# A change to a kernel

A Trainium2 kernel in raw Bass. Each change is traced through the code before it is run; then its result is given, and at the end why.

## The inputs

From the reference program:

~~~python
D_MODEL = 1024
BATCH = 1
SEQ = 2048
DEPTH = 1
MIX_WIDTH = D_MODEL
RET_WIDTH = MIX_WIDTH // 2
CONV_WIDTH = MIX_WIDTH - RET_WIDTH
RET_HEADS = 4
RET_HEAD_DIM = RET_WIDTH // RET_HEADS
CHUNK = 128
CONV_KERNEL = 31
MEM_LEN = 256
XATTN_HEADS = 4
XATTN_HEAD_DIM = D_MODEL // XATTN_HEADS
D_FF = 4 * D_MODEL
ROPE_THETA = 10000.0
EPS = 1e-6
IN_COLS = 4 * RET_WIDTH + 2 * CONV_WIDTH
kernel_name = "hybrid_retention_conformer_xattn_block"
_drawn_inputs = setup_inputs
def setup_inputs(seed: int = 0) -> dict:
    key = jax.random.key(seed)
    ks = jax.random.split(key, 24)
    f32 = jnp.float32
    def nrm(k, shape, scale):
        return jax.random.normal(k, shape, f32) * scale
    def gain(k, shape):
        return 1.0 + 0.05 * jax.random.normal(k, shape, f32)
    g0 = 1.0 - 2.0 ** (-5.0 - np.arange(RET_HEADS, dtype=np.float32))
    base_logit = jnp.asarray(np.log(g0) - np.log1p(-g0), f32)
    return {
        "x": jax.random.normal(ks[0], (BATCH, SEQ, D_MODEL), f32),
        "mem": jax.random.normal(ks[1], (BATCH, MEM_LEN, D_MODEL), f32),
        "positions": jnp.broadcast_to(jnp.arange(SEQ, dtype=jnp.int32), (BATCH, SEQ)),
        "mix_norm_w": gain(ks[2], (DEPTH, D_MODEL)),
        "w_in": nrm(ks[3], (DEPTH, D_MODEL, IN_COLS), D_MODEL ** -0.5),
        "ret_decay_f": base_logit[None] + 0.1 * jax.random.normal(ks[4], (DEPTH, RET_HEADS), f32),
        "ret_decay_b": base_logit[None] + 0.1 * jax.random.normal(ks[5], (DEPTH, RET_HEADS), f32),
        "ret_gn_w": gain(ks[6], (DEPTH, RET_WIDTH)),
        "ret_gn_b": nrm(ks[7], (DEPTH, RET_WIDTH), 0.02),
        "conv_w": nrm(ks[8], (DEPTH, CONV_KERNEL, 1, CONV_WIDTH), CONV_KERNEL ** -0.5),
        "conv_b": nrm(ks[9], (DEPTH, CONV_WIDTH), 0.02),
        "conv_ln_w": gain(ks[10], (DEPTH, CONV_WIDTH)),
        "conv_ln_b": nrm(ks[11], (DEPTH, CONV_WIDTH), 0.02),
        "w_out": nrm(ks[12], (DEPTH, MIX_WIDTH, D_MODEL), MIX_WIDTH ** -0.5),
        "xattn_norm_w": gain(ks[13], (DEPTH, D_MODEL)),
        "mem_norm_w": gain(ks[14], (DEPTH, D_MODEL)),
        "w_xq": nrm(ks[15], (DEPTH, D_MODEL, D_MODEL), D_MODEL ** -0.5),
        "w_xkv": nrm(ks[16], (DEPTH, D_MODEL, 2 * D_MODEL), D_MODEL ** -0.5),
        "w_xo": nrm(ks[17], (DEPTH, D_MODEL, D_MODEL), D_MODEL ** -0.5),
        "mlp_norm_w": gain(ks[18], (DEPTH, D_MODEL)),
        "w_ff1": nrm(ks[19], (DEPTH, D_MODEL, D_FF), D_MODEL ** -0.5),
        "w_ff2": nrm(ks[20], (DEPTH, D_FF, D_MODEL), D_FF ** -0.5),
        "final_norm_w": gain(ks[21], (D_MODEL,)),
    }
def setup_inputs(seed=0):
    import zlib
    import numpy as np
    out = dict(_drawn_inputs(seed))
    spreads = {}
    factors = {'ret_gn_w': 2.829,
     'ret_gn_b': 7.245,
     'conv_b': 3.812,
     'conv_ln_b': 6.903,
     'xattn_norm_w': 8.0,
     'mem_norm_w': 8.0,
     'mlp_norm_w': 6.601}
    for name, (base, spread) in spreads.items():
        noise = np.random.default_rng([zlib.crc32(name.encode()), seed]).standard_normal(out[name].shape)
        drawn = base * np.exp(spread * noise) if base else spread * noise
        out[name] = __import__('jax').numpy.asarray(drawn.astype(out[name].dtype))
    for name, factor in factors.items():
        out[name] = (out[name] * factor).astype(out[name].dtype)
    return out
~~~

## The kernel

This version passes the check below. Parts that the changes do not touch are left out, as marked.

~~~python
from contextlib import ExitStack
import numpy as np
import concourse.bass as bass
from concourse import mybir
F32 = mybir.dt.float32
F32R = mybir.dt.float32r
I32 = mybir.dt.int32
ALU = mybir.AluOpType
ACT = mybir.ActivationFunctionType
AX = mybir.AxisListType
P = 128
ROPE_THETA = 10000.0
# ... lines 13 to 15 left out
def build(nc, x, mem, positions, mix_norm_w, w_in, ret_decay_f, ret_decay_b, ret_gn_w, ret_gn_b,
          conv_w, conv_b, conv_ln_w, conv_ln_b, w_out, xattn_norm_w, mem_norm_w,
          w_xq, w_xkv, w_xo, mlp_norm_w, w_ff1, w_ff2, final_norm_w, rope_freq, out):
    S, D = x.shape[1], x.shape[2]
    M = mem.shape[1]
    KT = D // P
    NC = 512
    NS = S // NC
    HALF = S // 2
# ... lines 25 to 27 left out
    CT = CW // P
    TAPS = conv_w.shape[1]
    PAD = TAPS // 2
    HEADS = ret_decay_f.shape[1]
    HD = R // HEADS
    CH = S // P
    XH = 4
    XHD = D // XH
    FF = w_ff1.shape[2]
    FG = FF // D
    KSCALE = float(HD) ** -0.5
# ... lines 39 to 52 stand in the diff
    BP = len(SPLIT)
    PB = GP // 4
    G_HALF0 = HEADS * GP
    G_XO = NH * KT
    G_FF = G_XO + NH * KT
    G_PER_HALF = G_FF + FG * 2 * NH * KT
    J_HALF0 = HEADS * BP
# ... lines 60 to 66 left out
    proj_d = nc.dram_tensor("proj_d", [16, P, S], F32).ap()
    conv_d = nc.dram_tensor("conv_d", [CT, P, S], F32).ap()
    y_d = nc.dram_tensor("y_d", [KT, P, S], F32).ap()
    wqk_d = nc.dram_tensor("wqk_d", [XH, 2, P, KT, M], F32).ap()
    vwo_d = nc.dram_tensor("vwo_d", [2, KT, P, D], F32).ap()
    tab_d = nc.dram_tensor("tab_d", [2, P, S], F32).ap()
    es = ExitStack()
    with es:
        def sem(name):
            return es.enter_context(nc.semaphore(name))
        def alloc(stack, name, shape, dt):
            return stack.enter_context(nc.sbuf_tensor(name, shape, dt))
        ident = alloc(es, "ident", [P, P], F32)
        mean_mat = alloc(es, "mean_mat", [P, P], F32)
        sel = alloc(es, "sel", [P, P], F32)
        vec = alloc(es, "vec", [P, 60], F32)
        taps = alloc(es, "taps", [P, TAPS * CT], F32)
        cols = alloc(es, "cols", [P, 8], F32)
        eps, freq, half_pi, io_c = cols[:, 0:1], cols[:, 1:2], cols[:, 2:3], cols[:, 3:5]
        dec = alloc(es, "dec", [P, 2, HEADS], F32)
        lg = alloc(es, "lg", [P, 6, 2, HEADS], F32)
        zeta = alloc(es, "zeta", [P, 2, HEADS], F32)
        gch = alloc(es, "gch", [P, 2, HEADS], F32)
        junk = alloc(es, "junk", [P, 8], F32)
        mx, nb, sm, ri = (alloc(es, n, [P, 8], F32) for n in ("mx", "nb", "sm", "ri"))
        rt, rtx, nrt = (alloc(es, n, [P, 8], F32) for n in ("rt", "rtx", "nrt"))
        alloc(es, "to_4096", [P, 16], F32)
        with ExitStack() as over:
            wraw = alloc(over, "wraw", [P, 2, KT, P], F32)
        wrr = alloc(es, "wrr", [P, 2, KT, P], F32R)
        whi = alloc(es, "whi", [P, 2, KT, P], F32R)
        wlo = alloc(es, "wlo", [P, 2, KT, P], F32R)
        V_MIX, V_MEM, V_XN, V_MLP, V_FIN, V_CB, V_LNW, V_LNB, V_GNW, V_GNB = 0, 8, 16, 24, 32, 40, 44, 48, 52, 56
        ps = es.enter_context(nc.psum_tensor("ps", [P, 8, NC], F32))
        with ExitStack() as s1:
            xhi = alloc(s1, "xhi", [P, KT, NS, NC], F32R)
            xlo = alloc(s1, "xlo", [P, KT, NS, NC], F32R)
            mhi = alloc(s1, "mhi", [P, KT, M], F32R)
            mlo = alloc(s1, "mlo", [P, KT, M], F32R)
            with ExitStack() as s0:
                xt = alloc(s0, "xt", [P, 2, 4, D], F32)
                memt = alloc(s0, "memt", [P, 2, D], F32)
# ... lines 109 to 114 stand in the diff
            with ExitStack() as over:
                pos_i = alloc(over, "pos_i", [P, NC], I32)
# ... lines 117 to 124 stand in the diff
                return alloc(s2, name, list(shape), dt)
            qb_, qsb, vb, gb = (b2(n) for n in ("q_in", "q_sw", "v_in", "g_in"))
            q_rot_b, k_rot_b, q_f, q_b = (b2(n) for n in ("q_rot", "k_rot", "q_f", "q_b"))
            k_tok, v_tok, v_f, v_b = (b2(n, (P, CH, P)) for n in ("k_tok", "v_tok", "v_f", "v_b"))
            sT = b2("sT", (P, CH, P))
            io_t = sT[:, 0:3, :]
            y_b = b2("y_b", (P, NS, NC))
            st_f = b2("st_f", (P, CH, P))
            dmask = b2("dmask", (P, HEADS, P))
            xi_f, xi_b = b2("xi_f", (P, HEADS, P)), b2("xi_b", (P, HEADS, P))
            rec = b2("rec", (P, NC))
            st_b = b2("st_b", (P, CH, P))
            io_s = b2("io_s", (P, 2, P))
            cos_t, sin_t = b2("cos_t"), b2("sin_t")
            kb_, ksb = b2("k_in"), b2("k_sw")
            sg = b2("sg", (P, NS, NC))
            w1 = b2("w1", (P, 2, NC))
            cv = b2("cv", (P, CT, NC))
            cv_w = b2("cv_w", (P, 2, NC))
            cv_r = b2("cv_r", (P, NC))
        with ExitStack() as s3:
            def b3(name, shape, dt=F32, stack=s3):
                return alloc(stack, name, list(shape), dt)
            with ExitStack() as over:
                y_stage = b3("y_stage", (P, KT, NH, NC), F32, over)
            bhi, ahi, alo = (b3(n, (P, KT, NH, NC), F32R) for n in ("bhi", "ahi", "alo"))
            with ExitStack() as over:
                zfin = b3("zfin", (P, KT, NH, NC), F32, over)
            blo = b3("blo", (P, KT, NH, NC), F32R)
            res = b3("res", (P, KT, NH, NC))
            with ExitStack() as over:
                xs = b3("xs", (P, 2, 8, P), F32, over)
            wb = b3("wb", (P, 2, KT, P), F32R)
            rows = b3("rows", (P, 2, D))
            rstd = b3("rstd", (P, NH, NC))
            sq = b3("sq", (P, 2, NC))
            ssq = b3("ssq", (P, NH, NC))
            z = b3("z", (P, 2, NC))
            pr = sq[:, :, :].rearrange("p u (t m) -> p u t m", t=2)
            Y_ORDER = [4, 5, 6, 7, 0, 1, 2, 3]
            REGION = ((wrr, wb), (whi, wlo))
# ... lines 166 to 170 left out
        w_hi = sem("w_hi")
        w_ready = sem("w_ready")
        mm_done = sem("mm_done")
# ... lines 174 to 181 left out
        conv_step, acc_st = sem("conv_step"), sem("acc_st")
        st_st = [sem(f"st_st{n}") for n in range(NS)]
        kv_hi = sem("kv_hi")
        wt_hi, o_mm, m_mm = sem("wt_hi"), sem("o_mm"), sem("m_mm")
# ... lines 186 to 193 left out
        def wait_alone(eng, which, value):
            eng.wait_ge(which, value)
            eng.sem_inc(passed, 1)
# ... lines 197 to 206 left out
        tab_in, tab, tab_sin, tab_st = (sem(n) for n in ("tab_in", "tab", "tab_sin", "tab_st"))
        dec_in, iot, dec_dve, dec_act = (sem(n) for n in ("dec_in", "iot", "dec_dve", "dec_act"))
        l_tab, dpos, dlin, zero_st = sem("l_tab"), sem("dpos"), sem("dlin"), sem("zero_st")
        p_qs, p_ks, p_qf = sem("p_qs"), sem("p_ks"), sem("p_qf")
        r_q, r_k, q_rot, k_rot = sem("r_q"), sem("r_k"), sem("q_rotd"), sem("k_rotd")
        kt_mm, vt_mm, kt_ev, vt_ev = sem("kt_mm"), sem("vt_mm"), sem("kt_ev"), sem("vt_ev")
        v2 = sem("v2")
# ... lines 214 to 235 left out
        def _(sp):
            def load_weights(j, slot, src):
                sp.wait_ge(w_ready, j + 1)
                sp.dma_start(wraw[:, slot, :, :], src.rearrange("(k p) m -> p k m", p=P)).then_inc(w_full[slot], 16)
            def load_x(n):
                for t in range(4):
                    at = n * NC + t * P
                    sp.dma_start(xt[:, n % 2, t, :], x[0, at:at + P, :]).then_inc(x_in[n % 2][t], 16)
            load_x(0)
            def columns(slot, src):
                sp.dma_start(wraw[:, slot, :, :], src.rearrange("(k p) m -> p k m", p=P)).then_inc(w_full[slot], 16)
# ... lines 247 to 253 stand in the diff
                columns(1, w_xkv[0, :, bass.ds((KT + 2 * c) * P, P)])
            def proj_loads(c):
                split_of(c, "V0")
                columns(1, in_cols(c, "a"))
                split_of(c, "b")
                columns(0, w_xkv[0, :, bass.ds((KT + 2 * c + 1) * P, P)])
# ... lines 260 to 281 stand in the diff
            load_x(1)
            first_values(0)
            sp.dma_start(freq[:, :], rope_freq).then_inc(tab_in, 16)
            sp.dma_start(dec[:, 0, :], ret_decay_f[0:1, :].to_broadcast([P, HEADS])).then_inc(dec_in, 16)
            sp.dma_start(dec[:, 1, :], ret_decay_b[0:1, :].to_broadcast([P, HEADS])).then_inc(dec_in, 16)
            sp.wait_ge(xt_mm, KT)
# ... lines 288 to 291 left out
            with sp.Fori(1, HEADS) as c:
                sp.wait_ge(mm_done, GP * (c - 1) + GI["T1"] + 2)
                columns(0, in_cols(c, "b"))
                split_of(c - 1, "g")
# ... lines 296 to 298 left out
            def load_k(h):
                sp.dma_start(kb_[:, :], proj_d[4 + h]).then_inc(l_k, 16)
                sp.dma_start(ksb[0:H2, :], proj_d[4 + h, H2:P]).then_inc(l_ks, 16)
                sp.dma_start(ksb[H2:P, :], proj_d[4 + h, 0:H2]).then_inc(l_ks, 16)
# ... lines 303 to 307 left out
                sp.dma_start(qsb[H2:P, :], proj_d[h, 0:H2]).then_inc(l_qs, 16)
            def load_g(h):
                sp.dma_start(gb[:, :], proj_d[12 + h]).then_inc(l_g, 16)
            def load_conv(n):
                sp.dma_start(cv[:, :, :], conv_chunk(conv_d, n)).then_inc(c_in, 16)
            def conv_chunk(d, n):
# ... lines 314 to 327 stand in the diff
            load_g(0)
            for n in range(NS):
                sp.wait_ge(st_st[n], 1 + 16 * 4 * HEADS)
            leave_phase(sp)
            sp.wait_ge(phase, 5 * 1)
            load_conv(0)
# ... lines 334 to 336 left out
            load_k(1)
# ... lines 338 to 341 left out
            for h in range(HEADS):
# ... lines 343 to 345 left out
                if h + 2 < HEADS:
                    sp.wait_ge(k_rot, h + 2)
                    load_k(h + 2)
# ... lines 349 to 361 left out
                sp.dma_start(y_d[h, :, n * NC:S], y_b[:, n:NS, :].rearrange("p a b -> p (a b)")).then_inc(y_st, 16)
# ... lines 363 to 370 left out
            for h in range(2):
# ... lines 372 to 394 left out
                sp.wait_ge(w_ready, J + KT + 2)
                sp.wait_ge(xr_mm, 16 * h + 16)
                load_keys(0)
                sp.wait_ge(mm_done, G + G_XO)
# ... lines 399 to 406 left out
                for i in range(2, KT // 2):
                    for s in range(2):
                        sp.wait_ge(mm_done, G + G_XO + 4 * (i - 2) + (4 if i == 2 else 2 * s + 2))
                        load_values(i, s)
                sp.wait_ge(mm_done, G + G_XO + 12)
                with sp.Fori(0, FG) as g:
                    with sp.Fori(0, KT // 2) as i:
                        for s in range(2):
                            load_weights(J + J_FF + 16 * g + 2 * i + s, s,
                                         w_ff1[0, :, bass.ds((KT * g + 2 * i + s) * P, P)])
                    with sp.Fori(0, KT // 2) as i:
                        for s in range(2):
                            load_weights(J + J_FF + 16 * g + KT + 2 * i + s, s,
                                         w_ff2[0, bass.ds(g * D, D), bass.ds((2 * i + s) * P, P)])
        @block.gpsimd
        def _(pool):
# ... lines 423 to 433 left out
            pool.memset(junk[:, 2:3], 0.0).then_inc(w_ready, 2)
            def split_weights(j, full, slot, used, which=mm_done):
                pool.wait_ge(w_full[slot], full)
                if used is not None:
                    wait_alone(pool, which, used)
                pool.tensor_scalar(whi[:, slot, :, :], wraw[:, slot, :, :], 1.0, 0.0, ALU.mult, ALU.add).then_inc(w_hi, 1)
                pool.wait_ge(w_hi, j + 1)
                pool.tensor_tensor(wlo[:, slot, :, :], wraw[:, slot, :, :], whi[:, slot, :, :],
                                   ALU.subtract).then_inc(w_ready, 1)
            def proj_split(c, name, used, which=mm_done):
                split_weights(BP * c + SPLIT[name], 16 * FILLS * c + 16 * NTH[name] + 16, SLOT[name], used, which)
            def done(c, item):
                return GP * c + GI[item] + 1
# ... lines 447 to 451 left out
            proj_split(0, "b", None)
            pool.wait_ge(x_rc, 2)
            pool.tensor_scalar(memt[:, 1, :], memt[:, 1, :], rx[:, 17:18], None, ALU.mult).then_inc(x_high, 1)
            scale_x(1, 3)
            proj_split(0, "V0", None)
            scale_x(2, 4)
            scale_x(3, 5)
            def proj_splits(c):
# ... lines 460 to 472 stand in the diff
                proj_split(c, "V0", done(c - 1, "g3"))
                proj_splits(c)
            leave_phase(pool)
            def swapped_k(h):
                pool.wait_ge(l_ks, 32 * h + 32)
                pool.tensor_tensor(ksb[:, :], ksb[:, :], sin_t[:, :], ALU.mult).then_inc(p_ks, 1)
            def swapped_q(h):
                pool.wait_ge(l_qs, 32 * h + 32)
                pool.tensor_tensor(qsb[:, :], qsb[:, :], sin_t[:, :], ALU.mult).then_inc(p_qs, 1)
            def decayed_q(h):
                pool.wait_ge(q_rot, h + 1)
                if not isinstance(h, int) or h:
                    pool.wait_ge(y_mm, 4 * h)
                for dst, xi in ((q_f, xi_f), (q_b, xi_b)):
                    pool.tensor_tensor(dst[:, :].rearrange("p (c q) -> p c q", q=P),
                                       q_rot_b[:, :].rearrange("p (c q) -> p c q", q=P),
                                       xi[:, bass.ds(h, 1), :].to_broadcast([P, CH, P]), ALU.mult).then_inc(p_qf, 1)
# ... lines 490 to 493 left out
            def gated(h):
                for i in range(4):
                    pool.wait_ge(gate, 4 * h + i + 1)
                    pool.wait_ge(y_aff, 4 * h + i + 1)
                    dst = y_stage[:, HEADS - 1, i, :] if isinstance(h, int) and h == HEADS - 1 and i < NH else y_b[:, i, :]
# ... lines 499 to 503 left out
            pool.wait_ge(l_tab, 32)
            swapped_k(0)
            pool.wait_ge(mm_done, G_HALF0)
            pool.wait_ge(bank_free, G_HALF0 + G0)
# ... lines 508 to 518 left out
            pool.tensor_tensor(qsb[:, :], qsb[:, :], sin_t[:, :], ALU.mult).then_inc(p_qs, 1)
# ... lines 520 to 522 left out
            for s in range(2):
                split_weights(J_HALF0 + s, 16 * FILLS * HEADS + 16, s, G_HALF0)
# ... lines 525 to 557 left out
        def _(pe):
            def gemm(bank, slot, hi, lo, n, before=None, order=range(KT), block=None, whi=whi, wlo=wlo):
                o = ps[:, bank, 0:n]
                if block is not None:
                    pe.wait_ge(w_hi, block + 1)
                for k in order:
                    if before is not None:
                        before(k)
                    nc.tensor.matmul(o, whi[:, slot, k, :], hi(k), start=(k == order[0]), stop=False)
                    nc.tensor.matmul(o, whi[:, slot, k, :], lo(k), start=False, stop=False)
                if block is not None:
                    pe.wait_ge(w_ready, block + 3)
                for k in order:
                    last = nc.tensor.matmul(o, wlo[:, slot, k, :], hi(k), start=False, stop=(k == order[-1]))
                last.then_inc(mm_done, 1)
# ... lines 573 to 577 left out
            pe.transpose(ps[:, 5, 0:TAPS * CT], trow[0:TAPS * CT, :],
                         ident[0:TAPS * CT, 0:TAPS * CT]).then_inc(vec_mm, 1)
# ... lines 580 to 597 left out
            def flat(w, slot):
                return w[:, slot, :, :].rearrange("p k m -> p (k m)")
            def projections(c):
                def bank_taken(g):
                    if not isinstance(c, int) or g >= 4:
                        pe.wait_ge(proj_free[g % 4], PB * c + g // 4)
                def columns(name, n):
                    g = GI[f"{name}{n}"]
                    bank_taken(g)
                    gemm(g % 4, SLOT[name], lambda k: xhi[:, k, n, :], lambda k: xlo[:, k, n, :], NC,
                         block=BP * c + SPLIT[name] if n == 0 else None)
                def memory(name):
                    g = GI[name]
                    bank_taken(g)
                    gemm(g % 4, SLOT[name], lambda k: mhi[:, k, :], lambda k: mlo[:, k, :], M, block=BP * c + SPLIT[name])
# ... lines 613 to 629 stand in the diff
                    pe.wait_ge(w_full[slot], 16 * FILLS * c + 16 * NTH[f"Q{r}"] + 16)
                    for half in range(2):
                        bank_taken(g + half)
                        for k in range(4):
                            tr = pe.transpose(ps[:, (g + half) % 4, k * P:(k + 1) * P], wraw[:, slot, 4 * half + k, :], ident[:, :])
                        tr.then_inc(mm_done, 1)
                def keys_in(r):
                    slot, first, last = SLOT[f"Q{r}"], r == 0, r == 1
                    bank_left(pe, c, f"T{r}", 1)
                    bank_left(pe, c, f"K{r}")
                    kh, kl = khl[:, r, 0, :], khl[:, r, 1, :]
                    for k in range(KT):
                        if r == 0 and k % 2 == 0:
                            pe.wait_ge(pre_lo, 1 + 8 * c + k // 2 + 1)
                        high, low = (flat(w, slot)[:, k * P:(k + 1) * P] for w in (whi, wlo))
                        o = ps[:, 4 + k // 2, (k % 2) * M:(k % 2 + 1) * M]
                        nc.tensor.matmul(o, high, kh, start=first and k % 2 == 0, stop=False)
                        nc.tensor.matmul(o, high, kl, start=False, stop=False)
                        mm = nc.tensor.matmul(o, low, kh, start=False, stop=last and k % 2 == 1)
                    mm.then_inc(m_mm, 1)
                for item in ORDER:
                    kind, n = item[0], int(item[1])
                    if isinstance(c, int):
                        if item == "b0":
                            turn_x(0, 0, 2)
                            pe.wait_ge(xt_free, KT)
                        elif item == "b1":
# ... lines 657 to 664 left out
                    elif kind == "O":
# ... lines 666 to 670 left out
                    else:
                        columns(kind, n)
# ... lines 673 to 676 left out
            def key_tokens(h):
                pe.wait_ge(k_rot, h + 1)
                for i in range(4):
                    for c in range(4):
                        cc = 4 * i + c
                        last = pe.transpose(ps[:, 4 + i, c * P:(c + 1) * P], k_rot_b[:, cc * P:(cc + 1) * P], ident[:, :])
                    last.then_inc(kt_mm, 1)
            def value_tokens(h):
                pe.wait_ge(l_v, 16 * h + 16)
                for i in range(4):
                    pe.wait_ge(kt_ev, 4 * h + i + 1)
                    for c in range(4):
                        cc = 4 * i + c
                        last = pe.transpose(ps[:, 4 + i, c * P:(c + 1) * P], vb[:, cc * P:(cc + 1) * P], ident[:, :])
                    last.then_inc(vt_mm, 1)
            def core(h):
                pe.wait_ge(v2, 2 * h + 1)
# ... lines 694 to 696 left out
                for i in range(4):
                    for c in range(4):
                        cc = 4 * i + c
                        last = pe.matmul(ps[:, i, c * P:(c + 1) * P], k_tok[:, cc, :], v_f[:, cc, :], start=True, stop=True)
                    last.then_inc(kvf_mm, 1)
                pe.wait_ge(v2, 2 * h + 2)
                if not isinstance(h, int) or h:
                    pe.wait_ge(y_mul, 1 + 4 * h)
                for i in reversed(range(4)):
                    for c in range(4):
                        cc = 4 * i + c
                        last = pe.matmul(ps[:, 4 + i, c * P:(c + 1) * P], k_tok[:, cc, :], v_b[:, cc, :], start=True, stop=True)
                    last.then_inc(kvb_mm, 1)
                pe.wait_ge(q_rot, h + 1)
                pe.wait_ge(f_scan, 15 * h + 15)
                for i in range(4):
                    for c in range(4):
                        cc = 4 * i + c
                        last = pe.matmul(ps[:, i, c * P:(c + 1) * P], k_rot_b[:, cc * P:(cc + 1) * P],
                                         q_rot_b[:, cc * P:(cc + 1) * P], start=True, stop=True)
                    last.then_inc(s_mm, 1)
                pe.wait_ge(b_scan, 15 * h + 15)
                pe.wait_ge(p_qf, 2 * h + 2)
                for i in range(4):
                    pe.wait_ge(s_ev, 4 * h + i + 1)
                    for c in range(4):
# ... lines 723 to 726 left out
                        last = pe.matmul(o, st_b[:, cc, :], q_b[:, cc * P:(cc + 1) * P], start=False, stop=True)
                    last.then_inc(y_mm, 1)
# ... lines 729 to 731 left out
            def norms(h):
                pe.wait_ge(c_in, 16 * h + 16)
                pe.wait_ge(cen, 4 * h + 4)
                for c in range(CT):
                    last = pe.matmul(ps[:, 1, :], mean_mat[:, :], cv[:, c, :], start=(c == 0), stop=(c == CT - 1))
                last.then_inc(c_me, 1)
# ... lines 738 to 766 left out
            for h in range(2):
# ... lines 768 to 799 left out
                def scores(U):
                    hh, u = U // 4, U % 4
                    n = u // 2
                    high, low = (w[:, :, :, :].rearrange("p s k m -> p (s k m)") for w in REGION[hh % 2])
# ... lines 804 to 810 left out
                    for t in range(2):
                        o = ps[:, 4 + U % 2, t * M:(t + 1) * M]
                        tt = 2 * (u % 2) + t
                        for k in range(KT):
# ... lines 815 to 819 left out
                            last = pe.matmul(o, b, high[:, k * M:(k + 1) * M], start=False, stop=(k == KT - 1))
                    last.then_inc(sc_mm, 1)
                def turn_probs(U):
                    pe.wait_ge(p_nrm, 2 * (16 * h + U) + 2)
                    pe.wait_ge(pt_lo, 16 * h + U + 1)
                    for m in range(2):
                        for t in range(2):
                            last = pe.transpose(ps[:, 6 + U % 2, (2 * m + t) * P:(2 * m + t + 1) * P],
                                                pr[:, U % 2, t, m * P:(m + 1) * P], ident[:, :])
                    last.then_inc(pt_mm, 1)
                def token_sums():
                    pe.wait_ge(ss_done, 2 + Q_PER_HALF * h + 16)
                    pe.wait_ge(xr_cp, 16 * h + 16)
                    for n in range(NH):
                        for t in range(4):
                            last = pe.matmul(ps[:, 7, 4 * n + t:4 * n + t + 1], ssq[:, n, t * P:(t + 1) * P],
                                             mean_mat[:, 0:1], start=True, stop=True)
                    last.then_inc(n_mm, 2)
# ... lines 838 to 842 left out
                def out_product(i, idx):
# ... lines 844 to 847 left out
                    high, low = REGION[i % 2]
                    gemm(idx, s, lambda k: ahi[:, k, n, :], lambda k: alo[:, k, n, :], NC,
                         (lambda k: pe.wait_ge(pt_lo, 16 * h + 4 * (k // 2) + 4 + 2 * n)) if i == 0 and s == 0 else None,
                         whi=high, wlo=low)
# ... lines 852 to 881 left out
                for n in range(NH):
                    pe.wait_ge(zf, 16 * h + (16 if h == 0 else 8 * n + 8))
                    for t in range(4):
# ... lines 885 to 887 left out
                        for k in range(KT):
                            last = pe.transpose(ps[:, 4 + 2 * (t % 2) + k // 4, (k % 4) * P:(k % 4 + 1) * P],
                                                zfin[:, k, n, t * P:(t + 1) * P], ident[:, :])
                            if k % 4 == 3:
                                last.then_inc(f_tr, 1)
# ... lines 893 to 898 left out
        def _(act):
# ... lines 900 to 906 left out
            act.dma_start(trow[0:TAPS * CT, :], conv_w.rearrange("a t b (c p) -> (a t b c) p", p=P)).then_inc(vec_in, 16)
# ... lines 908 to 910 left out
            def square(src, to, done):
                if done >= 2:
                    act.wait_ge(x_sq, done - 1)
                act.activation(sqj[:, done % 2, :], src, ACT.Square, accum_out=ssx[:, to:to + 1]).then_inc(x_sq, 1)
# ... lines 915 to 918 left out
            def root(first, last, count):
                act.wait_ge(x_sq, count)
                act.activation(rx[:, first:last], ssx[:, first:last], ACT.Sqrt, bias=eps[:, :], scale=1.0 / D).then_inc(x_rt, 1)
# ... lines 922 to 947 left out
            with act.Fori(0, HEADS) as c:
                def evacuated(name, n):
                    g = GI[f"{name}{n}"]
                    act.wait_ge(mm_done, GP * c + g + 1)
                    return ps[:, g % 4, :], proj_free[g % 4]
                def store(name, tile, *chunks):
                    for n in chunks:
                        if name == "q":
                            bank_left(act, c, f"a{n}")
                        else:
                            act.wait_ge(st_st[n], 1 + 64 * c + 16 * "qkvg".index(name))
                        src, left = evacuated(name, n)
                        act.activation(st[:, n, :], src, ACT.Copy).then_inc(left, 1)
                        bank_left(act, c, f"{name}{n}")
                        act.dma_start(proj_d[tile + c, :, n * NC:(n + 1) * NC], st[:, n, :]).then_inc(st_st[n], 16)
                def gate(n):
                    act.wait_ge(st_st[n], 1 + 64 * c)
                    src, left = evacuated("b", n)
                    act.activation(st[:, n, :], src, ACT.Sigmoid).then_inc(left, 1)
                def high(name, dst):
                    g = GI[name]
                    act.wait_ge(mm_done, GP * c + g + 1)
                    act.activation(dst, ps[:, g % 4, 0:M], ACT.Copy).then_inc(kv_hi, 1)
                def query_high(r):
                    slot, g = SLOT[f"Q{r}"], GI[f"T{r}"]
                    for half in range(2):
                        act.wait_ge(mm_done, GP * c + g + half + 1)
                        act.activation(whi[:, slot, 4 * half:4 * half + 4, :].rearrange("p k m -> p (k m)"),
                                       ps[:, (g + half) % 4, :], ACT.Copy).then_inc(wt_hi, 1)
# ... lines 977 to 986 left out
                def made(first):
                    for m in range(first, first + 2):
                        made_high(m)
                    for m in range(first, first + 2):
                        made_store(m)
                act.wait_ge(tab_st, 1 + 32 * c)
                wait_alone(act, m_mm, 1 + 2 * c)
                act.dma_start(pos_i[:, :], positions[0:1, bass.ds(c * NC, NC)].to_broadcast([P, NC])).then_inc(tab_in, 16)
                gate(0)
                gate(1)
                wait_alone(act, o_mm, 1 + 2 * c)
                high("V0", vhl[:, 0, 0, :])
                gate(2)
                gate(3)
                act.wait_ge(tab, 9 * c + 9)
                act.activation(ang[:, :], ang[:, :], ACT.Sin).then_inc(tab_sin, 1)
                act.activation(turns[:, :], turns[:, :], ACT.Sin, bias=half_pi[:, :], scale=-1.0).then_inc(tab_sin, 1)
                act.wait_ge(tab_sin, 2 * c + 2)
# ... lines 1005 to 1034 stand in the diff
                for d, xi in ((0, xi_f), (1, xi_b)):
                    s = lg[:, 5, d, h:h + 1]
                    act.activation(xi[:, h, :], io_s[:, d, :], ACT.Exp, scale=s).then_inc(dec_act, 1)
                    act.activation(zeta[:, d, h:h + 1], io_c[:, d:d + 1], ACT.Exp, scale=s).then_inc(dec_act, 1)
            act.activation(gch[:, :, :], lg[:, 5], ACT.Exp, scale=float(P)).then_inc(dec_act, 1)
            def key_evac(h):
# ... lines 1041 to 1049 left out
            def weighted_values(h):
                act.wait_ge(vt_ev, 4 * h + 4)
                if not isinstance(h, int) or h:
                    wait_alone(act, kvb_mm, 4 * h)
                act.activation(v_f[:, :, :], v_tok[:, :, :], ACT.Copy, scale=zeta[:, 0, bass.ds(h, 1)]).then_inc(v2, 1)
                act.activation(v_b[:, :, :], v_tok[:, :, :], ACT.Copy, scale=zeta[:, 1, bass.ds(h, 1)]).then_inc(v2, 1)
            def affine(h):
                for i in range(4):
                    wait_alone(act, y_mul, 1 + 4 * h + i + 1)
                    act.activation(y_b[:, i, :], y_b[:, i, :], ACT.Identity, bias=vec[:, bass.ds(V_GNB + h, 1)],
                                   scale=vec[:, bass.ds(V_GNW + h, 1)]).then_inc(y_aff, 1)
# ... lines 1061 to 1069 left out
            def spreads(h):
                if not isinstance(h, int) or h:
# ... lines 1072 to 1138 left out
            for h in range(2):
                G = G_HALF0 + G_PER_HALF * h
                H = H_PER_HALF * h
                Q = Q_PER_HALF * h
                def residual(i, u, hb, qb, norm, order=S_FIRST, half=None):
                    for idx, (s, n) in enumerate(order):
# ... lines 1145 to 1149 left out
                        act.activation(bhi[:, 2 * i + s, n, :], res[:, 2 * i + s, n, :], ACT.Copy,
                                       scale=vec[:, bass.ds(norm + 2 * i + s, 1)]).then_inc(hi_done, 1)
# ... lines 1152 to 1191 left out
                if h == 0:
                    act.wait_ge(mm_done, G + G_FF + 32 * (FG - 1) + 16)
                    for k in Y_ORDER:
                        act.dma_start(y_stage[:, k, :, :].rearrange("p a b -> p (a b)"), y_d[k, :, HALF:S]).then_inc(y_in[k], 16)
# ... lines 1196 to 1202 left out
                if h == 0:
                    act.wait_ge(mm_done, G + G_PER_HALF)
# ... lines 1205 to 1222 left out
        def _(dve):
# ... lines 1224 to 1230 left out
            dve.tensor_copy(taps[:, :], ps[:, 5, 0:TAPS * CT]).then_inc(vec_ok, 1)
# ... lines 1232 to 1257 left out
            dve.memset(upad[:, 0:PAD], 0.0).then_inc(pad_ok, 1)
            dve.memset(upad[:, PAD + S:], 0.0).then_inc(pad_ok, 1)
# ... lines 1260 to 1273 left out
            with dve.Fori(0, HEADS) as c:
                def gated(n):
                    g = GI[f"a{n}"]
                    bank_left(dve, c, f"b{n}")
                    dve.wait_ge(mm_done, GP * c + g + 1)
                    dve.tensor_tensor(upad[:, PAD + n * NC:PAD + (n + 1) * NC], ps[:, g % 4, :], st[:, n, :],
                                      ALU.mult).then_inc(proj_free[g % 4], 1)
                def low(name, order, hl):
                    g = GI[name]
                    dve.wait_ge(kv_hi, 4 * c + order + 1)
                    dve.tensor_tensor(hl[:, 1, :], ps[:, g % 4, 0:M], hl[:, 0, :], ALU.subtract).then_inc(proj_free[g % 4], 1)
                def query_low(r):
                    slot, g = SLOT[f"Q{r}"], GI[f"T{r}"]
                    for half in range(2):
                        cut = slice(4 * half, 4 * half + 4)
                        dve.wait_ge(wt_hi, 4 * c + 2 * r + half + 1)
                        dve.tensor_tensor(wlo[:, slot, cut, :].rearrange("p k m -> p (k m)"), ps[:, (g + half) % 4, :],
                                          whi[:, slot, cut, :].rearrange("p k m -> p (k m)"), ALU.subtract).then_inc(proj_free[(g + half) % 4], 1)
                def made_low(m):
                    dve.wait_ge(pre_hi, 8 * c + m + 1)
                    dve.tensor_tensor(pst[:, m % 2, 1, :], ps[:, 4 + m % 4, :], pst[:, m % 2, 0, :], ALU.subtract).then_inc(pre_lo, 1)
                def tap(t):
                    src = upad[:, t:t + S]
                    dve.wait_ge(conv_step, 1 + TAPS * c + t)
                    if t == 0:
                        dve.wait_ge(acc_st, 1 + 16 * c)
                        ins = dve.tensor_scalar(acc[:, :], src, taps[:, bass.ds(c, 1)], vec[:, bass.ds(V_CB + c, 1)],
                                                ALU.mult, ALU.add)
                    else:
                        ins = dve.scalar_tensor_tensor(out=acc[:, :], in0=src, scalar=taps[:, bass.ds(CT * t + c, 1)],
                                                       in1=acc[:, :], op0=ALU.mult, op1=ALU.add)
                    ins.then_inc(conv_step, 1)
# ... lines 1306 to 1308 left out
                dve.wait_ge(conv_step, 1 + TAPS * c)
                low("V0", 0, vhl[:, 0])
# ... lines 1311 to 1321 left out
                gated(0)
                gated(1)
                low("V1", 1, vhl[:, 1])
                gated(2)
                gated(3)
                bank_left(dve, c, "a3")
# ... lines 1328 to 1346 stand in the diff
            dve.sem_inc(bank_free, G_HALF0 + G0)
            leave_phase(dve)
            def decay_masks():
                dve.wait_ge(iot, 5)
                dve.tensor_scalar(io_t[:, 1, :], io_t[:, 0, :], 0.0, None, ALU.max).then_inc(dpos, 1)
# ... lines 1352 to 1357 left out
                                                  in1=dmask[:, h, :], op0=ALU.mult, op1=ALU.add), 11 + h)
                dve.wait_ge(dec_act, 2 + 4 * HEADS + 1)
                step(dve.tensor_scalar(zeta[:, :, :], zeta[:, :, :], KSCALE, None, ALU.mult), 11 + HEADS)
            def rotate_k(h):
                dve.wait_ge(l_k, 16 * h + 16)
# ... lines 1363 to 1368 stand in the diff
                dve.tensor_tensor(qb_[:, :], qb_[:, :], cos_t[:, :], ALU.mult).then_inc(r_q, 1)
                dve.wait_ge(r_q, h + 1)
                dve.wait_ge(p_qs, h + 1)
                dve.tensor_tensor(q_rot_b[:, :], qb_[:, :], qsb[:, :], ALU.add).then_inc(q_rot, 1)
            def scans(h):
                dve.wait_ge(y_mm, 4 * h)
                for c in range(CH - 1):
# ... lines 1376 to 1378 left out
                    dve.scalar_tensor_tensor(out=st_f[:, c + 1, :], in0=st_f[:, c, :], scalar=gch[:, 0, bass.ds(h, 1)],
                                             in1=ps[:, c // 4, (c % 4) * P:(c % 4 + 1) * P],
                                             op0=ALU.mult, op1=ALU.add).then_inc(f_scan, 1)
                for m in range(CH - 1):
# ... lines 1383 to 1386 left out
                    dve.scalar_tensor_tensor(out=st_b[:, c - 1, :], in0=st_b[:, c, :], scalar=gch[:, 1, bass.ds(h, 1)],
# ... lines 1388 to 1417 left out
            dve.wait_ge(l_tab, 32)
# ... lines 1419 to 1452 left out
            for h in range(2):
                G = G_HALF0 + G_PER_HALF * h
                H = H_PER_HALF * h
                Q = Q_PER_HALF * h
                def residual(i, g, hb, qb, norm, order=S_FIRST, half=None):
                    for idx, (s, n) in enumerate(order):
                        e = 4 * i + idx
                        m = 2 * i + s
                        dve.wait_ge(mm_done, g + e + 1)
# ... lines 1462 to 1523 left out
                def hidden(g):
                    with dve.Fori(0, KT // 2) as i:
                        for s in range(2):
                            for n in range(NH):
                                e = 4 * i + 2 * s + n
                                gg = G + G_FF + 32 * g + e
                                dve.wait_ge(mm_done, gg + 1)
# ... lines 1531 to 1537 left out
                def add_hidden(g, squares):
                    with dve.Fori(0, KT // 2) as i:
                        for s in range(2):
                            for n in range(NH):
# ... lines 1542 to 1544 left out
                                dve.wait_ge(mm_done, gg + 1)
# ... lines 1546 to 1596 left out
~~~

## The check

Each version is built for the chip and then run in the instruction-level simulator with its race detector on. The run must end, and the outputs must be finite and agree with the reference within bounds. A version can fail by a data race, a semaphore race, a deadlock, NaN or inf, wrong values, a read of memory that it has not written, or a refusal by the build. The simulator fills memory that was never written with NaN and refuses most reads of bytes that still belong to an earlier tile. The race detector takes semaphore waits and drains, with what follows from them, as order. Queue order serves between TensorE's matmuls and transposes, except in the row-tile case below; on another engine it does not order a compute instruction's write after an earlier compute instruction's read, whatever the distance. It also counts as data races, when nothing orders them, two engines on one PSUM bank and 32-partition quadrant, reads included; two matmuls from different row tiles of one tiling mode into one bank and quadrant; and two Pool instructions in which different Q7 cores both read or both write the same 16 partitions, the cores being counted from each operand's start partition. A wait on an engine's compute instruction covers its earlier compute instructions. Most reads of SBUF or PSUM bytes last written under another tensor's name are refused, padding included.

## Change 1, to the kernel above

~~~diff
--- before.py
+++ after.py
@@ -39,14 +39,14 @@
     XSCALE = float(XHD) ** -0.5
     assert HD == P and CT == HEADS == XH == NS == 4 and KT == 8 and NH == 2 and M == 2 * P and TAPS == 31
     COL = {"q": 0, "k": 4, "v": 8, "g": 12, "a": 16, "b": 20}
-    ORDER = ["b0", "b1", "V0", "b2", "b3", "a0", "a1", "V1", "a2", "a3", "q0", "q1", "K0", "q2", "q3",
-             "k0", "K1", "k1", "k2", "O0", "k3", "v0", "O1", "v1", "T0", "v2", "M0", "v3",
-             "g0", "T1", "g1", "M1", "g2", "g3"]
+    ORDER = ["b0", "b1", "V0", "b2", "b3", "a0", "a1", "V1", "a2", "a3", "q0", "q1", "O0", "q2", "q3",
+             "k0", "k1", "O1", "k2", "k3", "v0", "v1", "K0", "T0", "v2", "M0", "v3",
+             "g0", "g1", "K1", "T1", "g2", "M1", "g3"]
     GI, GP = {}, 0
     for item in ORDER:
         GI[item] = GP
         GP += {"O": 0, "M": 0, "T": 2}.get(item[0], 1)
-    SLOT = {"b": 0, "V0": 1, "a": 1, "V1": 0, "q": 0, "K0": 1, "k": 1, "K1": 0, "O0": 0, "v": 0, "O1": 1, "Q0": 1, "g": 1, "Q1": 0}
+    SLOT = {"b": 0, "V0": 1, "a": 1, "V1": 0, "q": 0, "O0": 1, "k": 1, "O1": 0, "v": 0, "K0": 1, "Q0": 1, "g": 1, "K1": 0, "Q1": 0}
     NTH = {name: [m for m in SLOT if SLOT[m] == s].index(name) for name, s in SLOT.items()}
     FILLS = 7
     SPLIT = {name: i for i, name in enumerate(m for m in SLOT if m[0] != "Q")}
@@ -109,6 +109,9 @@
                 vrow, trow = alloc(s0, "vrow", [P, P], F32), alloc(s0, "trow", [P, P], F32)
                 sqj = alloc(s0, "sqj", [P, 2, D], F32)
                 ssx, rx = alloc(s0, "ssx", [P, 18], F32), alloc(s0, "rx", [P, 18], F32)
+            upad = alloc(s1, "upad", [P, S + 2 * PAD + 2], F32)
+            acc = alloc(s1, "acc", [P, S], F32)
+            alloc(s1, "k_room", [P, 2528], F32)
             vhl = alloc(s1, "vhl", [P, 2, 2, M], F32R)
             with ExitStack() as over:
                 khl = alloc(over, "khl", [P, 2, 2, M], F32R)
@@ -117,8 +120,6 @@
             ang = alloc(s1, "ang", [P, NC], F32)
             turns = alloc(s1, "turns", [P, NC], F32)
             pst = alloc(s1, "pst", [P, 2, 2, NC], F32R)
-            upad = alloc(s1, "upad", [P, S + 2 * PAD + 2], F32)
-            acc = alloc(s1, "acc", [P, S], F32)
             st = alloc(s1, "st", [P, NS, NC], F32)
         with ExitStack() as s2:
             def b2(name, shape=(P, S), dt=F32):
@@ -247,7 +248,7 @@
             def rows_of(slot, src):
                 sp.dma_start(wraw[:, slot, :, :].rearrange("p k m -> p (k m)"), src).then_inc(w_full[slot], 16)
             def split_of(c, name):
-                sp.wait_ge(w_ready, BP * c + SPLIT[name] + 3)
+                wait_alone(sp, w_ready, BP * c + SPLIT[name] + 3)
             def in_cols(c, name):
                 return w_in[0, :, bass.ds((c + COL[name]) * P, P)]
             def first_values(c):
@@ -260,22 +261,22 @@
                 split_of(c, "V1")
                 columns(0, in_cols(c, "q"))
                 split_of(c, "a")
+                rows_of(1, w_xo[0, bass.ds(2 * c * P, P), :])
+                split_of(c, "O0")
+                columns(1, in_cols(c, "k"))
+                split_of(c, "q")
+                rows_of(0, w_xo[0, bass.ds((2 * c + 1) * P, P), :])
+                split_of(c, "O1")
+                columns(0, in_cols(c, "v"))
+                split_of(c, "k")
                 columns(1, w_xkv[0, :, bass.ds(2 * c * P, P)])
                 split_of(c, "K0")
-                columns(1, in_cols(c, "k"))
-                split_of(c, "q")
+                columns(1, w_xq[0, :, bass.ds(2 * c * P, P)])
+                split_of(c, "v")
                 columns(0, w_xkv[0, :, bass.ds((2 * c + 1) * P, P)])
-                split_of(c, "K1")
-                rows_of(0, w_xo[0, bass.ds(2 * c * P, P), :])
-                split_of(c, "O0")
-                columns(0, in_cols(c, "v"))
-                split_of(c, "k")
-                rows_of(1, w_xo[0, bass.ds((2 * c + 1) * P, P), :])
-                split_of(c, "O1")
-                columns(1, w_xq[0, :, bass.ds(2 * c * P, P)])
                 sp.wait_ge(mm_done, GP * c + GI["T0"] + 2)
                 columns(1, in_cols(c, "g"))
-                split_of(c, "v")
+                split_of(c, "K1")
                 columns(0, w_xq[0, :, bass.ds((2 * c + 1) * P, P)])
             columns(0, in_cols(0, "b"))
             sp.dma_start(memt[:, :, :], mem.rearrange("b (s p) d -> p (b s) d", p=P)).then_inc(mem_in, 16)
@@ -314,14 +315,16 @@
                 return d[:, :, n * NC:(n + 1) * NC].rearrange("c p n -> p c n")
             sp.wait_ge(tab_st, 1 + 32 * HEADS)
             sp.wait_ge(m_mm, 1 + 2 * HEADS)
+            sp.wait_ge(acc_st, 1 + 16 * HEADS)
+            sp.wait_ge(tab_st, 1 + 32 * HEADS)
+            for n in range(NS):
+                sp.wait_ge(st_st[n], 1 + 16 * 4)
+            sp.dma_start(sin_t[:, :], tab_d[0]).then_inc(l_tab, 16)
+            load_k(0)
+            sp.wait_ge(mm_done, GP * (HEADS - 1) + GI["K1"] + 1)
+            sp.dma_start(cos_t[:, :], tab_d[1]).then_inc(l_tab, 16)
             for s in range(2):
                 sp.wait_ge(pre_st[s], 1 + 16 * 4 * HEADS)
-            sp.wait_ge(acc_st, 1 + 16 * HEADS)
-            sp.dma_start(sin_t[:, :], tab_d[0]).then_inc(l_tab, 16)
-            sp.dma_start(cos_t[:, :], tab_d[1]).then_inc(l_tab, 16)
-            for n in range(NS):
-                sp.wait_ge(st_st[n], 1 + 16 * 4)
-            load_k(0)
             sp.wait_ge(mm_done, G_HALF0)
             load_v(0)
             load_q(0)
@@ -460,13 +463,13 @@
                 proj_split(c, "a", done(c, "V0"))
                 proj_split(c, "V1", done(c, "b3"))
                 proj_split(c, "q", done(c, "V1"))
-                proj_split(c, "K0", done(c, "a3"))
-                proj_split(c, "k", done(c, "K0"))
-                proj_split(c, "K1", done(c, "q3"))
-                proj_split(c, "O0", done(c, "K1"))
-                proj_split(c, "v", 1 + 2 * c + 1, o_mm)
-                proj_split(c, "O1", done(c, "k3"))
+                proj_split(c, "O0", done(c, "a3"))
+                proj_split(c, "k", 1 + 2 * c + 1, o_mm)
+                proj_split(c, "O1", done(c, "q3"))
+                proj_split(c, "v", 1 + 2 * c + 2, o_mm)
+                proj_split(c, "K0", done(c, "k3"))
                 proj_split(c, "g", 1 + 2 * c + 1, m_mm)
+                proj_split(c, "K1", done(c, "v3"))
             proj_splits(0)
             with pool.Fori(1, HEADS) as c:
                 proj_split(c, "b", 1 + 2 * c, m_mm)
@@ -613,17 +616,20 @@
                 def values_out(r):
                     slot, first, last = SLOT[f"O{r}"], r == 0, r == 1
                     bank_left(pe, c, f"V{r}")
-                    pe.wait_ge(w_ready, BP * c + SPLIT[f"O{r}"] + 3)
+                    pe.wait_ge(w_hi, BP * c + SPLIT[f"O{r}"] + 1)
                     if r == 0:
                         pe.wait_ge(pre_lo, 1 + 8 * c)
                     for m in range(2):
                         vh, vl = (vhl[:, r, part, m * P:(m + 1) * P] for part in range(2))
                         for o in range(2):
-                            bank = ps[:, 4 + 2 * m + o, :]
-                            high, low = (flat(w, slot)[:, o * NC:(o + 1) * NC] for w in (whi, wlo))
-                            nc.tensor.matmul(bank, vh, high, start=first, stop=False)
-                            nc.tensor.matmul(bank, vh, low, start=False, stop=False)
-                            mm = nc.tensor.matmul(bank, vl, high, start=False, stop=last)
+                            high = flat(whi, slot)[:, o * NC:(o + 1) * NC]
+                            nc.tensor.matmul(ps[:, 4 + 2 * m + o, :], vh, high, start=first, stop=False)
+                            nc.tensor.matmul(ps[:, 4 + 2 * m + o, :], vl, high, start=False, stop=False)
+                    pe.wait_ge(w_ready, BP * c + SPLIT[f"O{r}"] + 3)
+                    for m in range(2):
+                        for o in range(2):
+                            mm = nc.tensor.matmul(ps[:, 4 + 2 * m + o, :], vhl[:, r, 0, m * P:(m + 1) * P],
+                                                  flat(wlo, slot)[:, o * NC:(o + 1) * NC], start=False, stop=last)
                     mm.then_inc(o_mm, 1)
                 def query_rows(r):
                     slot, g = SLOT[f"Q{r}"], GI[f"T{r}"]
@@ -1005,30 +1011,28 @@
                 act.dma_start(tab_d[0, :, bass.ds(c * NC, NC)], ang[:, :]).then_inc(tab_st, 16)
                 act.dma_start(tab_d[1, :, bass.ds(c * NC, NC)], turns[:, :]).then_inc(tab_st, 16)
                 high("V1", vhl[:, 1, 0, :])
-                store("q", 0, 0, 1)
+                store("q", 0, 0, 1, 2, 3)
+                store("k", 4, 0, 1)
+                wait_alone(act, o_mm, 1 + 2 * c + 2)
+                made(0)
+                store("k", 4, 2)
+                made(2)
+                store("k", 4, 3)
+                store("v", 8, 0, 1)
                 wait_alone(act, tab_st, 1 + 32 * c + 32)
                 high("K0", khl[:, 0, 0, :])
-                store("q", 0, 2, 3)
-                store("k", 4, 0)
+                query_high(0)
+                store("v", 8, 2, 3)
+                store("g", 12, 0, 1)
                 high("K1", khl[:, 1, 0, :])
-                store("k", 4, 1, 2, 3)
-                store("v", 8, 0)
-                wait_alone(act, o_mm, 1 + 2 * c + 2)
-                made(0)
-                store("v", 8, 1)
-                query_high(0)
-                made(2)
-                store("v", 8, 2, 3)
-                store("g", 12, 0)
                 query_high(1)
-                store("g", 12, 1)
+                act.wait_ge(conv_step, 1 + TAPS * c + TAPS)
+                act.dma_start(conv_d[c], acc[:, :]).then_inc(acc_st, 16)
+                store("g", 12, 2)
                 wait_alone(act, m_mm, 1 + 2 * c + 2)
                 made(4)
-                store("g", 12, 2)
                 made(6)
                 store("g", 12, 3)
-                act.wait_ge(conv_step, 1 + TAPS * c + TAPS)
-                act.dma_start(conv_d[c], acc[:, :]).then_inc(acc_st, 16)
             leave_phase(act)
             act.wait_ge(iot, 5)
             for h in range(HEADS):
@@ -1328,19 +1332,17 @@
                 def taps_of(first, last):
                     for t in range(first, last):
                         tap(t)
-                taps_of(0, 5)
-                low("K0", 2, khl[:, 0])
-                taps_of(5, 11)
-                low("K1", 3, khl[:, 1])
-                taps_of(11, 22)
+                taps_of(0, 16)
                 made_low(0)
                 made_low(1)
-                tap(22)
+                taps_of(16, 18)
+                made_low(2)
+                made_low(3)
+                taps_of(18, 24)
+                low("K0", 2, khl[:, 0])
                 query_low(0)
-                made_low(2)
-                tap(23)
-                made_low(3)
                 taps_of(24, TAPS)
+                low("K1", 3, khl[:, 1])
                 query_low(1)
                 for m in range(4, 8):
                     made_low(m)
@@ -1363,6 +1365,8 @@
                 dve.tensor_tensor(kb_[:, :], kb_[:, :], cos_t[:, :], ALU.mult).then_inc(r_k, 1)
                 dve.wait_ge(r_k, h + 1)
                 dve.wait_ge(p_ks, h + 1)
+                if isinstance(h, int) and h == 0:
+                    dve.wait_ge(mm_done, G_HALF0)
                 dve.tensor_tensor(k_rot_b[:, :], kb_[:, :], ksb[:, :], ALU.add).then_inc(k_rot, 1)
             def rotate_q(h):
                 dve.wait_ge(l_q, 16 * h + 16)
~~~

### Trace

1. The diff, hunk by hunk.
- `ORDER`/`SLOT`: O0 and O1 move ahead of K0 and K1. This alters `GI`, `NTH`, `SPLIT`, and the slots of O0 and O1.
- s1 layout: `upad`, `acc` and a 10112-byte `k_room` come first.
- SP: `split_of` uses `wait_alone`, and the fills of wraw slots 0 and 1 are reordered. sin, k and cos load earlier, with the `pre_st` wait after them.
- Pool: the split order and its `used` waits change.
- PE: `values_out` issues whi products before wlo products, on banks 4 to 7.
- ACT: the evacuation order and the place of the conv_d store change.
- DVE: the tap interleave changes, and `rotate_k(0)` gains a wait on mm_done.

2. Indices. b0=0, b1=1, V0=2, b2=3, b3=4, a0=5, a1=6, V1=7, a2=8, a3=9, q0=10, q1=11, q2=12, q3=13, k0=14, k1=15, k2=16, k3=17, v0=18, v1=19, K0=20, T0=21-22, v2=23, v3=24, g0=25, g1=26, K1=27, T1=28-29, g2=30, g3=31. GP=32 and PB=8, so each bank still has eight uses. SPLIT is b0, V0 1, a2, V1 3, q4, O0 5, k6, O1 7, v8, K0 9, g10, K1 11, giving BP=12. Pool runs b, V0, a, V1, q, O0, k, O1, v, K0, g, K1, the same order, so `w_hi >= j+1` and `w_ready >= j+3` name the right splits.

3. Do the fills match NTH? Slot 1 lists V0, a, O0, k, K0, Q0, g. Slot 0 lists b, V1, q, O1, v, K1, Q1. Each has seven, equal to FILLS. SP issues the slots in those orders. Each refill follows the preceding split in that slot, except g after Q0 and b after Q1. Those follow the T0 and T1 transposes through `mm_done`, which is right because Q data is read from wraw by PE. No w_full count has two unconsumed fills in flight.

4. Are whi/wlo overwritten early? O0 waits a3 and k waits `o_mm` 2+2c (O0 done). O1 waits q3 and v waits `o_mm` 3+2c (O1 done). K0 waits k3 and g waits `m_mm` 2+2c (M0 done). K1 waits v3. ACT writes Q0 over K0's halves only after mm_done of T0, and K0 is earlier on PE, where matmuls complete in program order. The same holds for Q1 over K1. Closed by these waits.

5. Is `values_out` still one sum? O0 issues `vh*high` with start=True over the full 512 columns of each of banks 4 to 7, then `vl*high`, then `vh*wlo`. O1 never starts, and its last pass stops. Between O0 and O1 only q2, q3, k0 and k1 run, on banks 0 to 3, so nothing clears the bits. The Trainium skill's PSUM page makes first_mm a whole-bank clear, and here the start covers the bank once. The high products wait `w_hi` and the low ones `w_ready`. Pool reading whi beside PE is read against read. Closed.

6. Banks 4 to 7 between users. O0 at c waits `pre_lo` 1+8c, so all eight made_low of c-1 have read them. M0 for k=0,2,4,6 waits pre_lo 2+8c to 5+8c, which are made_low 0 to 3. Each follows its made_high through pre_hi. ACT's made(4) waits `m_mm` 3+2c. Closed.

7. Deadlock at c=1. ACT stores q0-q3, k0 and k1, then waits for O1. PE reaches O1 after k1, which needs only q1 evacuated. made(0) needs made_low(0,1), which follow taps 0-15; tap 0 needs the prior conv_d store, already issued. made(2) needs taps 16-17 only. DVE `low("K0")` after tap 23 needs ACT high K0. PE K0 needs bank 0 free of k2, stored earlier. query_high(0) needs T0 on banks 1 and 2, free after k3 and v0. M0 needs DVE low K0 and query_low(0), neither behind an item after M0. v3, g0 and g1 follow, on banks 0, 1, 2. K1 (bank 3) needs v2. T1 needs v3 and g0. ACT then waits for all 31 taps; DVE taps 24-30 need nothing of ACT beyond query_high(0). DVE low K1 and query_low(1) follow, releasing M1. g3 needs K1 off bank 3, done by DVE. No cycle appears. The last trip is the same.

8. Increment order on `proj_free`, shared by ACT and DVE. A bank's next gemm waits for the prior evacuation, and the next evacuator waits for that gemm's mm_done, so increments are ordered. kv_hi order V0, V1, K0, K1 matches low's 0 to 3. `wait_alone` on SP adds an increment to `passed`; no printed line waits on it.

9. Space. The printed fixed allocations sum to 2912 + 24576 = 27488 bytes. s1 is 147456 (x and mem) + 8320 + 8192 + 10112 + 4096 + 4096 + 8192 + 8192 = 198656. s2 as printed is 195 KiB = 199680, already larger and unchanged. The peak does not grow.

10. s2 over s1, offsets from the s1 base. upad 147456-155776, acc to 163968, k_room to 174080, vhl to 178176, ang/turns (and khl, pos_i) to 182272, pst to 190464, st to 198656. cos is 140288-148480, sin to 156672, k_in to 164864, k_sw to 173056.
sin covers upad and acc; `acc_st` 1+16*HEADS implies the last tap and the store. k_in and k_sw cover acc and unused k_room. cos covers mlo and the start of upad; mlo's last reader is K1 of c=3, and SP waits exactly GP*3+GI["K1"]+1. tab_st covers tab_d, and st_st >= 65 covers head 0's k rows in proj_d. k_rot lies in xhi, read up to g3; the added `mm_done, G_HALF0` closes it. v_in, q and g loads follow G_HALF0, so sg over vhl/khl is fed only after PE ended.

11. khl against ang/turns. `wait_alone(act, tab_st, 1+32c+32)` precedes high K0. The next pos_i load waits m_mm 1+2c, so M1 of the previous trip has read khl. Closed.

12. s1 over s0, relative to 147456. xt slot 0 is 0-16384 and slot 1 to 32768, memt to 40960, vrow/trow to 41984, sqj to 50176, ssx/rx to 50344. upad's pads formerly lay in slot 1 (chunk 3) and now lie in slot 0 (chunk 2, turned earlier), so the old order suffices. acc follows a gated write. st[3] now covers rx, but gate(3) waits for b3, hence for the scaling. pst comes after O1.
pos_i moves from slot 0 (4096) to slot 1 (30720-32768), and vhl to 26624. Has chunk 3 been transposed when ACT starts its loop? PE's `turn_x` calls for chunks 1 to 3 and ACT's lines 922 to 947 are left out. ACT's loop comes after its prologue, but the pos_i load has no printed wait naming chunk 3. This stays open, with no failing order shown.

13. Weighing. Slot reuse, semaphore counts, PSUM sums and the early table and k loads all hold on printed lines. The riskiest moved access whose order is visible is the cos load over mlo, closed by the K1 mm_done wait. The residual risk is a race of the first pos_i load with chunk 3 in xt, decided in omitted prologue lines. The forecast is a pass.

Verdict before the run: it passes the check (chance of passing: 77 in 100).

### Result

The version passed the check. It also gave the right result on a Trainium2 chip.

## Why change 1 passed

A near version failed with a data race:

~~~text
RaceCondition: Single-core race (core 0)
WRITE(k_rot) without proper synchronization with prior op READ(xhi) which is PE instruction #3184, but this WRITE is only synchronized with PE instructions through #3162.
Prior Instruction I-3283 :  PE Matmult out=[dt.float32@ps_set+1536:[[4096, 128], [1, 512]]] in=[dt.float32r@xhi_set+11776:[[16384, 128], [1, 512]], dt.float32r@wlo_set+1664:[[2048, 128], [1, 128]]] start_tensor_calc=False stop_tensor_calc=False tile_size=(128, 128) tile_position=(0, 0) 
[cut]
~~~

From that version to this one:

~~~diff
--- before.py
+++ after.py
@@ -1366,4 +1366,6 @@
                 dve.wait_ge(r_k, h + 1)
                 dve.wait_ge(p_ks, h + 1)
+                if isinstance(h, int) and h == 0:
+                    dve.wait_ge(mm_done, G_HALF0)
                 dve.tensor_tensor(k_rot_b[:, :], kb_[:, :], ksb[:, :], ALU.add).then_inc(k_rot, 1)
             def rotate_q(h):
~~~

The easiest place to break is the first `k_rot` write. By the printed allocations `k_rot` spans bytes 40960-49152 of the overlay, inside `xhi`, which PE reads until g3 of c=3.

The near version differs only by the absence of `dve.wait_ge(mm_done, G_HALF0)`. Its message names the write of `k_rot` against a PE read of `xhi_set+11776`. That is byte 47104, k=5, n=3; with `ps_set+1536` (bank 3) and `wlo_set+1664` (slot 1, k=5) it is the g3 product.

The early SP loads now reach no further on PE than M1 of c=3, through `sp.wait_ge(m_mm, 1 + 2 * HEADS)`; the K1 wait, count 3*32+27+1 = 124, stands only before the cos load and lies earlier on PE. M1 comes just before g3, and only g3 brings `mm_done` to 128 = `G_HALF0`. The message fits: #3184 is the 22nd matmul after #3162, which is g3's wlo product for k=5.

Before the change, `store("g", 12, 3)` preceded ACT's store to `conv_d`, and SP waited `acc_st` before loading sin, cos and k. So `l_k` and `l_tab` carried g3's completion to DVE. The change moves that store ahead of `store("g", 12, 2)`, which removes that order, and the added wait restores it.

The cos load over `mlo` is closed by the K1 wait, and already by the `m_mm` wait before it. In `values_out`, the only `start=first` products come first in each bank, so the later parts accumulate. The deciding rule is in the check's text and the message: a write over another engine's earlier read needs an order by waits.

The trace in hindsight. The forecast was right. Step 10 decided it: it placed `k_rot` in `xhi`, named g3 as last reader and named the added wait. It did not say that the moved `conv_d` store had carried this order before. Recounting confirms K1=27, GP=32, BP=12, seven fills per slot, 27488 fixed bytes, 198656 for s1 and 199680 for s2. Step 12 left the first `pos_i` load over chunk 3 of `xt` open on omitted lines, and "so the old order suffices" for the pads leans there too. The pass settles both for the checker. The chip run shows only right values.

To carry over. When a change moves a DMA store earlier on its queue, list every later wait on that store's semaphore and check what else it used to prove finished, especially last reads of memory that a next-phase tile overlays.
